# A change to a kernel

A Trainium2 kernel in raw Bass. Each change is traced through the code before it is run; then its result is given, and at the end why.

## The inputs

From the reference program:

~~~python
D_MODEL = 1024
BATCH = 1
SEQ = 256
DEPTH = 2
GRID_W = 64
CTX_LEN = 256
EPS = 1e-6
POOL_WINDOWS = (2, 4, 8, 16)
POOL_GROUPS = 4
POOL_GROUP_DIM = D_MODEL // 16
POOL_WIDTH = POOL_GROUPS * POOL_GROUP_DIM
SGU_CHUNK = 128
SGU_HEADS = 4
SGU_HEAD_DIM = D_MODEL // 16
SGU_WIDTH = SGU_HEADS * SGU_HEAD_DIM
NA_HEAD_DIM = 64
NA_HEADS = D_MODEL // 128
NA_WIDTH = NA_HEADS * NA_HEAD_DIM
NA_KH = 8
NA_KW = 16
ROPE_THETA = 10000.0
N_BRANCH = 3
D_FF = 4 * D_MODEL
P_END = POOL_WIDTH
U_END = P_END + SGU_WIDTH
VS_END = U_END + SGU_WIDTH
Q_END = VS_END + NA_WIDTH
K_END = Q_END + NA_WIDTH
V_END = K_END + NA_WIDTH
PROJ_COLS = V_END + N_BRANCH * D_MODEL
SPLIT_POINTS = (P_END, U_END, VS_END, Q_END, K_END, V_END)
N_MIXERS = 3
D_FF_2 = 4 * D_MODEL
NORM_EPS = 1e-6
ROPE_BASE = 10000.0
A_HEADS = 8
A_DQK = D_MODEL // (2 * A_HEADS)
A_DV = D_MODEL // A_HEADS
A_CHUNK = 128
A_IN = 2 * A_HEADS * A_DQK + A_HEADS * A_DV + D_MODEL + 4 * A_HEADS
SWA_HEADS = 16
def setup_inputs(seed=0):
    out = dict(first_inputs(seed))
    for name, value in second_inputs(seed + 1).items():
        if name != "x":
            out[name + "_2"] = value
    return out
def setup_inputs(seed=0):
    import zlib
    import numpy as np
    out = dict(_drawn_inputs(seed))
    spreads = {}
    factors = {'na_rpb': 7.042,
     'norm_mix_2': 6.592,
     'norm_ffn_2': 4.599,
     'mlstm_head_norm_2': 8.0,
     'swa_sink_2': 8.0,
     'final_norm_2': 2.797}
    for name, (base, spread) in spreads.items():
        noise = np.random.default_rng([zlib.crc32(name.encode()), seed]).standard_normal(out[name].shape)
        drawn = base * np.exp(spread * noise) if base else spread * noise
        out[name] = jnp.asarray(drawn.astype(out[name].dtype))
    for name, factor in factors.items():
        out[name] = (out[name] * factor).astype(out[name].dtype)
    return out
~~~

## The kernel

This version passes the check below. Parts that the changes do not touch are left out, as marked.

~~~python
from contextlib import ExitStack
import numpy as np
import concourse.bass as bass
from concourse import mybir
F32 = mybir.dt.float32
F32R = mybir.dt.float32r
ALU = mybir.AluOpType
ACT = mybir.ActivationFunctionType
AX_X = mybir.AxisListType.X
P = 128
D = 1024
KC = D // P
# ... lines 13 to 19 left out
HD = 64
# ... lines 21 to 43 left out
def make_plan():
# ... lines 45 to 58 left out
        ph = dict(kind=kind, norm=n["norm"], head=n["head"], x=n["x"], s=n["s"], u=n["u"], mu=n["mu"], **kw)
# ... lines 60 to 80 left out
        ph.update(steps=steps, end=n["u"])
# ... lines 82 to 99 left out
    for layer in range(4):
        block, l = layer // 2, layer % 2
        cols = ALL if l == 0 else LAT
# ... lines 103 to 141 left out
        phase("to_h", tiles=((0,) * 7 + (4,)) * 2, splits=16, mods=in_ff2, at=at2, spread=spread, src="ff", gate=5, name="ff2", **base)
# ... lines 143 to 148 left out
def build(nc, io):
    plan, bank_of, nth = make_plan()
    ctx = ExitStack()
    with ctx:
# ... lines 153 to 160 left out
        with nc.sbuf_tensor("hid", [P, 32, 512], F32) as hid:
# ... lines 162 to 169 left out
        with nc.sbuf_tensor("x0_h", [P, 4, 512], F32R) as x0_h, nc.sbuf_tensor("x0_l", [P, 4, 512], F32R) as x0_l:
# ... lines 171 to 212 left out
        win = hid[:, 4:8, :].rearrange("p a n -> p (a n)").rearrange("p (k g n) -> p k g n", k=2, g=4)
# ... lines 214 to 218 left out
        loge = hid[:, 0:8, :]
        hs = hid[:, 8:16, :]
# ... lines 221 to 251 left out
        s_xh = sem("input_rounded")
        s_xl = sem("input_split")
# ... lines 254 to 346 left out
        for ph in plan:
# ... lines 348 to 428 left out
        for ph in plan:
# ... lines 430 to 442 left out
        for ph in plan:
# ... lines 444 to 467 left out
        for ph in plan:
# ... lines 469 to 514 left out
        def hidden_pair(g):
            if g == 0:
                return x0_h[:, :, :], x0_l[:, :, :]
            return tuple(x[:, 4 * (g % 2):4 * (g % 2) + 4, :] for x in (a_h, a_l))
        def hidden_free(ph, g):
            return release[ph["steps"][max(g - 2, 0)]["s"] - (1 if g < 3 else 0)]
# ... lines 521 to 530 left out
        for ph in plan:
# ... lines 532 to 535 left out
        before = None
        for ph in plan:
# ... lines 538 to 553 left out
        def _(sp):
# ... lines 555 to 565 left out
            def load_cond(ph):
                if ph["name"] == "m_out":
                    sp.wait_ge(s_mpt, 4 * MH)
                else:
                    sp.wait_ge(s_xl, ph["x"])
# ... lines 571 to 606 left out
            for ph in plan:
                kind = ph["kind"]
                if kind == "load_ctx":
                    sp.wait_ge(s_xl, ph["x"])
# ... lines 611 to 633 left out
        def _(pe):
# ... lines 635 to 649 left out
            def fm(st, u, w, c, src, n, ks=range(KC), wait_input=None):
                out = bank(u)[:, 0:n]
                for k in ks:
                    if k == KC // 2:
                        second_half(st)
                    if wait_input is not None:
                        pe.wait_ge(s_xl, wait_input + k + 1)
# ... lines 657 to 676 left out
            def first_tiles(need, *tiles):
                ws = [tile(st) for st, _ in tiles]
                outs = [[bank(st["u"] + j)[:, 0:form.get("n", 256)] for j in range(st["units"])] for st, form in tiles]
                def chunk(i, k):
                    st, form = tiles[i]
                    kw = dict(skip_group_check=True)
                    pe.wait_ge(s_xh, need + k + 1)
# ... lines 684 to 689 left out
                    pe.wait_ge(s_xl, need + k + 1)
# ... lines 691 to 791 left out
            for ph in plan:
# ... lines 793 to 827 left out
                elif kind == "b1_in":
# ... lines 829 to 834 left out
                    for i, st in list(enumerate(steps))[1 + ph["l"]:]:
                        w, u = tile(st), st["u"]
                        if i == 5:
                            pe.wait_ge(s_xl, ph["x"])
# ... lines 839 to 951 left out
                elif kind == "to_h" and ph["src"] != "ff":
                    for i, st in enumerate(ph["steps"]):
# ... lines 954 to 956 left out
                        if ph["src"] == "m" and i == 0:
                            for ks in (range(0, 3), range(3, 8)):
                                if ks[0]:
                                    mean_square(MH - 1)
                                for k in ks:
                                    if k == KC // 2:
                                        second_half(st)
                                    pe.wait_ge(s_xl, ph["x"] - KC + k + 1)
# ... lines 965 to 976 left out
                elif kind == "to_h":
                    for i in range(2):
                        u = ph["steps"][8 * i + 7]["u"]
                        for kb in range(8):
# ... lines 981 to 983 left out
                            pe.wait_ge(s_xl, ph["x"] + g + 1)
                            for c in range(4):
                                out = (bank(u + c) if kb == 0 else PS[:, bank_of[u + c], :])[:, 0:cols]
                                for k in range(4):
                                    if k == 2:
                                        second_half(st)
                                    mm = product(out, [view4(x)[:, k, P * c:P * c + P] for x in w],
                                                 [x[:, k, 0:cols] for x in hidden_pair(g)], kb == 0 and k == 0,
# ... lines 992 to 1109 left out
                elif kind == "s_heads":
                    x0, p0 = ph["head"], ph["head"]
                    def pair_scores(v):
                        ch, qt = v // 2, v % 2
                        pe.wait_ge(s_rot, ch + 3)
                        if v >= 2:
                            pe.wait_ge(s_exp, x0 + v - 1)
# ... lines 1117 to 1125 left out
                    def pair_turn(v):
                        pe.wait_ge(s_probd, v + 1)
                        if v:
                            pe.wait_ge(s_pta, x0 + v)
# ... lines 1130 to 1134 left out
                    def pair_values(p):
                        pe.wait_ge(s_pta, x0 + 2 * p + 2)
# ... lines 1137 to 1170 left out
                    for v in range(16):
# ... lines 1172 to 1177 left out
                        if v == 15:
                            pe.wait_ge(s_exp, x0 + 16)
# ... lines 1180 to 1185 left out
        def _(act):
# ... lines 1187 to 1219 left out
            def round_hidden(ph, g):
# ... lines 1221 to 1224 left out
                if g:
                    act.wait_ge(*hidden_free(ph, g))
                nc.scalar.activation(hidden_pair(g)[0][:, :, 0:cols],
                                     hid[:, 4 * (g % 8):4 * (g % 8) + 4, 0:cols], ACT.Copy).then_inc(s_xh, 1)
            def rounded_norm(ph, j):
# ... lines 1230 to 1234 left out
                ins.then_inc(s_xh, 1)
# ... lines 1236 to 1243 left out
            for ph in plan:
# ... lines 1245 to 1316 left out
                elif kind == "ff1":
                    for i, st, u in steps_of(ph):
                        for c in range(2):
                            copy_unit(u + c, hid[:, 2 * i + c, 0:cols], slice(0, cols), ACT.Relu)
                        if i == 12:
                            round_hidden(ph, 0)
                elif kind == "to_h" and ph["src"] == "ff":
# ... lines 1324 to 1386 left out
                elif kind == "post":
                    def round_y(c):
# ... lines 1389 to 1392 left out
                        nc.scalar.activation((m_h if c < 4 else a_h)[:, c, 0:cols], yT[:, c, 0:cols], ACT.Copy,
                                             scale=0.5).then_inc(s_xh, 1)
# ... lines 1395 to 1432 left out
                elif kind == "m_heads":
# ... lines 1434 to 1469 left out
                    def round_out(hh):
                        act.wait_ge(s_hn, hh + 1)
                        nc.scalar.activation(m_h[:, hh, :], hs[:, hh, :], ACT.Copy).then_inc(s_xh, 1)
# ... lines 1473 to 1517 left out
                elif kind == "s_heads":
                    x0, p0 = ph["head"], ph["head"]
                    def pair_exps(v):
                        act.wait_ge(s_nm, x0 + v + 1)
                        if v >= 3:
                            act.wait_ge(s_tr, x0 + v - 2)
# ... lines 1524 to 1527 left out
                    def pair_turned(v):
                        p, qt = v // 2, v % 2
                        act.wait_ge(s_tr, x0 + v + 1)
# ... lines 1531 to 1550 left out
        def _(dve):
# ... lines 1552 to 1562 left out
            def split_w(n):
# ... lines 1564 to 1566 left out
                for i, c in enumerate(split_cols(n)):
# ... lines 1568 to 1570 left out
                    V.tensor_tensor(w_l[:, n % 2, c], ring[:, slot_of[split_raw[n]], c],
                                    w_h[:, n % 2, c].bitcast(F32), ALU.subtract).then_inc(s_wl, 1)
            def split_half(n, i):
# ... lines 1574 to 1576 left out
                V.tensor_tensor(w_l[:, n % 2, c], ring[:, slot_of[split_raw[n]], c],
                                w_h[:, n % 2, c].bitcast(F32), ALU.subtract).then_inc(s_wl, 1)
# ... lines 1579 to 1592 left out
                            dve.wait_ge(s_dve, last[v])
                        sc = silu[:, layer // 2, 4 * half + k, v:v + 1]
                        out = acc_of(key)[:, v, :]
                        if half == 0 and k == 0:
                            ins = V.tensor_scalar(out, w[:, k, :], sc, None, ALU.mult)
                        else:
                            ins = V.scalar_tensor_tensor(out=out, in0=w[:, k, :], scalar=sc, in1=out, op0=ALU.mult, op1=ALU.add)
                        if k == 3 and v == nv - 1:
                            ins.then_inc(s_mtile, 1)
                        else:
                            steps[0] += 1
                            last[v] = steps[0]
                            ins.then_inc(s_dve, 1)
            dotted = [0]
            def mod_dots(key, ks):
                layer, b, half = key
                nv = mod_vectors(key)
                w = raw_slot(dve, mod_raw[key]).rearrange("p (j k) -> p j k", j=2)
                if ks[0] == 0:
                    dve.wait_ge(s_cond, 16 * (2 if layer == 2 and 1 < b < 10 else 3 if layer > 1 else 1))
                    if half:
                        dve.wait_ge(s_mtile, mod_count[key] - 1)
                for i in range(2 * nv) if len(ks) == 4 else ks:
                    j, v = divmod(i, nv)
                    out = w[:, j, :]
                    if v < nv - 1:
                        out = dots
                        if dotted[0]:
                            dve.wait_ge(s_dve, dotted[0])
                    ins = V.tensor_tensor_reduce(out, w[:, j, :], cond[:, v, :], 1.0, 0.0, ALU.mult, ALU.add,
                                                 mod[:, layer % 2, 4 * b + 2 * half + j, v:v + 1])
                    if i == 2 * nv - 1:
                        ins.then_inc(s_mtile, 1)
                    elif v < nv - 1:
                        steps[0] += 1
                        dotted[0] = steps[0]
                        ins.then_inc(s_dve, 1)
            def mod_columns(st):
                if st["modu"] is None:
                    return
                layer, b, _ = st["modkey"]
                nv, mu = mod_vectors(st["modkey"]), st["modu"]
                if by_dots(st["modkey"]):
                    dve.wait_ge(s_mtile, mod_count[st["modkey"]])
                else:
                    dve.wait_ge(s_mcsum, summed[mu])
                m = mod[:, layer % 2, :, :]
                b0 = V_BMOD + 48 * layer + 4 * b
                sums = m[:, 4 * b:4 * b + 4, 0:nv]
                if st["modkey"] in by_pe:
                    src = PS[:, 2 + b // 2, 0:8].rearrange("p (c n) -> p c n", n=2)
                elif by_dots(st["modkey"]):
                    src = sums
                else:
                    for v in range(nv):
                        ins = V.tensor_reduce(sums[:, :, v], PS[:, 6 + v, :].rearrange("p (c n) -> p c n", n=P),
                                              AX_X, ALU.add)
                    step(ins)
                    src = sums
                ins = V.tensor_tensor(sums, src, vec[:, b0:b0 + 4].unsqueeze(2).broadcast_to([P, 4, nv]), ALU.add)
                if b in (3, 9):
                    which = 0 if b == 3 else 1
                    vg = (V_N1, V_N2)[which]
                    step(ins)
                    out = gain[:, which, :, 0:nv]
                    step(V.tensor_scalar(out, m[:, 24 * which + 8:24 * which + 16, 0:nv], 1.0, None, ALU.add))
                    ins = V.tensor_tensor(out, out, vec[:, vg + KC * layer:vg + KC * layer + KC]
                                          .unsqueeze(2).broadcast_to([P, KC, nv]), ALU.mult)
                ins.then_inc(s_mcol, 1)
            def steps_of(ph):
                for i, st in enumerate(ph["steps"]):
                    if split_before_mods(ph, st):
                        split_w(st["s"] + 1)
                    for key, ks in st["parts"] if not st["late"] else ():
                        last = [None, None] if ks[0] == 0 else last
                        mod_tile(key, st, last, ks)
                    split_w(st["s"] + 1)
                    yield i, st, st["u"]
                    if not st["late"]:
                        mod_columns(st)
# ... lines 1673 to 1678 stand in the diff
                cs = aux[:, A_ROPE:A_ROPE + 512].rearrange("p (s n) -> p s n", s=2)
                cos, sin = tiles_of(cs[:, 0, :]), tiles_of(cs[:, 1, :])
                if ph["block"] == 0 and c < 4:
                    cos, sin = cos[:, :, ::-1], sin[:, :, ::-1]
                x, tmp = tiles_of(rope_chunk(ph, c)), pt[:, 1, 0, 0:2, :]
                dve.wait_ge(s_unit, u + 1)
                V.tensor_tensor(tmp, tiles_of(PS[:, bank_of[u], 0:LAT]), sin, ALU.mult)
                step(V.tensor_tensor(x, x, cos, ALU.mult))
                V.tensor_tensor(x, x, tmp, ALU.add).then_inc(s_free[bank_of[u]], 1)
                wait_unit(dve, u)
            def sine_part(u, r):
                dve.wait_ge(s_unit, u + 1)
                if r >= 2:
                    dve.wait_ge(s_rot, r - 1)
                V.tensor_tensor(turned[:, r % 2, :], PS[:, bank_of[u], 0:LAT], aux[:, A_ROPE + LAT:A_ROPE + 2 * LAT],
                                ALU.mult).then_inc(s_free[bank_of[u]], 1)
            def weighted_square(c):
                x = h[:, c, 0:LAT]
                if c == KC - 1:
                    out, done = nrm[:, 0, 0:LAT], s_sq7
                else:
                    out, done = (weighted[c % 3] if c else ssum[:, 0:LAT]), s_wsq
                    if c >= 4:
                        dve.wait_ge(s_wadd, c - 3)
                V.scalar_tensor_tensor(out=out, in0=x, scalar=final_w[:, c:c + 1], in1=x, op0=ALU.mult, op1=ALU.mult
                                       ).then_inc(done, 1)
            def scaled(ph, j):
                k, parts = norm_item(ph, j)
                if j >= 2:
                    dve.wait_ge(s_xl, ph["x"] + j - 1)
                for s, c in parts:
                    ins = V.scalar_tensor_tensor(out=nrm[:, j % 2, c], in0=h[:, k, c],
                                                 scalar=gain[:, ph["which"], k, s:s + 1],
                                                 in1=rs[:, c], op0=ALU.mult, op1=ALU.mult)
                ins.then_inc(s_nrm, 1)
            def rest_norm(ph, j):
                k, parts = norm_item(ph, j)
                dve.wait_ge(s_xh, ph["x"] + j + 1)
                for s, c in parts:
                    ins = V.scalar_tensor_tensor(
                        out=a_l[:, k, c], in0=nrm[:, j % 2, c],
                        scalar=mod[:, ph["layer"] % 2, 24 * ph["which"] + k, s:s + 1],
                        in1=a_h[:, k, c].bitcast(F32), op0=ALU.add, op1=ALU.subtract)
                ins.then_inc(s_xl, 1)
            def context_norm(ph, chunks):
                for j in chunks[::2]:
                    scaled(ph, KC + j)
                    scaled(ph, KC + j + 1)
                    rest_norm(ph, KC + j)
                    rest_norm(ph, KC + j + 1)
            def normed_gate_input(ph):
                nt = ph["cols"] // P
                for tt in range(nt):
                    wait_unit(dve, ph["steps"][2]["u"] + tt)
                x = vs_tm[:, 0:nt, :]
                total, var, inv = (lnst[:, j, 0:nt] for j in range(3))
                sq = pt[:, 0, :, :, :].rearrange("p a b n -> p (a b n)").rearrange("p (t n) -> p t n", t=4)[:, 0:nt, :]
                step(V.tensor_reduce(total, x, AX_X, ALU.add))
                step(V.tensor_scalar(total, total, 1.0 / 256, None, ALU.mult))
                step(V.tensor_tensor(x, x, total.unsqueeze(2).broadcast_to([P, nt, 256]), ALU.subtract))
                step(V.tensor_tensor(sq, x, x, ALU.mult))
                step(V.tensor_reduce(var, sq, AX_X, ALU.add))
                V.tensor_scalar(var, var, 1.0 / 256, None, ALU.mult).then_inc(s_lnv, 1)
                dve.wait_ge(s_lns, ph["l"] + 1)
                V.tensor_tensor(x, x, inv.unsqueeze(2).broadcast_to([P, nt, 256]), ALU.mult).then_inc(s_sgu, 1)
            def small_unit(ph, u, what, c):
                if what == "rope":
                    rotate(ph, u, c)
                elif what == "pool":
                    copy_unit(u, pooled[:, c, 0:cols], slice(0, cols))
                elif what == "wp":
                    dve.wait_ge(s_unit, u + 1)
                    v = V_PS + 2 * ph["l"] + c
                    src, hi = PS[:, bank_of[u], 0:cols], m_h[:, c, 0:cols]
                    step(V.tensor_scalar(hi, src, vec[:, v:v + 1], None, ALU.mult))
                    V.scalar_tensor_tensor(out=m_l[:, c, 0:cols], in0=src, scalar=vec[:, v:v + 1],
                                           in1=hi.bitcast(F32), op0=ALU.mult, op1=ALU.subtract
                                           ).then_inc(s_free[bank_of[u]], 1)
                else:
                    dve.wait_ge(s_unit, u + 1)
                    x, hi = uT[:, c, 0:cols], m_h[:, 2 + c, 0:cols]
                    step(V.tensor_tensor(x, PS[:, bank_of[u], 0:cols], x, ALU.mult))
                    step(V.tensor_copy(hi, x))
                    V.tensor_tensor(m_l[:, 2 + c, 0:cols], x, hi.bitcast(F32), ALU.subtract
# ... lines 1763 to 1769 left out
            for ph in plan:
# ... lines 1771 to 1831 left out
                elif kind == "mix":
# ... lines 1833 to 1861 left out
                            dve.wait_ge(s_pv, x)
                        V.tensor_copy(pt[:, 0, 1, 0:nk // P, :],
                                      PS[:, 3, 0:nk].rearrange("p (k n) -> p k n", n=P)).then_inc(s_ptd, 1)
                    def out(i):
                        x = ph["head"] + i
                        pair, qs = unit_parts(ph, i)[:2]
                        dve.wait_ge(s_pv, x + 1)
                        src = PS[:, 7, 0:P][:, ::-1]
                        hi, lo = m_h[:, 4 + pair, qs], m_l[:, 4 + pair, qs]
                        step(V.tensor_copy(hi, src))
                        V.tensor_tensor(lo, src, hi.bitcast(F32), ALU.subtract).then_inc(s_o, 1)
                    def branches(g, c):
                        uu = tiles[3 * g + 2]["u"] + 2 * c
                        for b in range(2):
                            wait_unit(dve, tiles[3 * g + b]["u"] + c)
                            dve.wait_ge(s_unit, uu + b + 1)
                            gt = gate[:, 2 * b + c, 0:cols]
                            out = yT[:, 2 * g + c, 0:cols] if b == 0 else gt
                            V.scalar_tensor_tensor(out=out, in0=gt, scalar=1.0, in1=PS[:, bank_of[uu + b], 0:cols],
                                                   op0=ALU.add, op1=ALU.mult).then_inc(s_free[bank_of[uu + b]], 1)
                    if ph["l"] == 0:
                        dve.wait_ge(s_srs, 64)
                    rowmax(0)
                    inverse(0)
                    if per == 2:
                        split_w(s0 + 1)
                    for i in range(n):
                        g, r = divmod(i, per)
                        if i >= 1:
                            out(i - 1)
                        probs_t(i)
                        if i + 1 < n:
                            rowmax(i + 1)
                        if per == 4 and r == 0:
                            split_w(s0 + 3 * g + 1)
                        if r == per - 3 or (per == 2 and r == 0):
                            split_w(s0 + 3 * g + 2)
                        if i + 1 < n:
                            inverse(i + 1)
                        if r == per - 2:
                            branches(g, 0)
                            split_w(s0 + 3 * g + 3)
                            branches(g, 1)
                        if per == 2 and r == 1:
                            split_w(s0 + 3 * g + 4)
                    split_w(s0 + 13)
                    out(n - 1)
                elif kind == "post":
                    def rest_y(c):
                        dve.wait_ge(s_xh, ph["x"] + c + 1)
                        hi, lo = ((m_h, m_l) if c < 4 else (a_h, a_l))
                        V.scalar_tensor_tensor(out=lo[:, c, 0:cols], in0=yT[:, c, 0:cols], scalar=0.5,
                                               in1=hi[:, c, 0:cols].bitcast(F32), op0=ALU.mult, op1=ALU.subtract
                                               ).then_inc(s_xl, 1)
                    def gate_unit(c):
                        return ph["steps"][c // 2 - 1]["u"] + c % 2 if c >= 2 else ph["u"] - 2 + c
                    for i, st, u in steps_of(ph):
                        if i == 4:
                            rest_y(0)
                            rest_y(1)
                        for j in range(4 if i >= 3 else 0):
                            c = 4 * (i - 3) + j
                            wait_unit(dve, gate_unit(c))
                            dve.wait_ge(s_unit, u + j + 1)
                            gt, y = gate_a[:, c, 0:cols], yT[:, c, 0:cols]
                            V.scalar_tensor_tensor(out=gt, in0=gt, scalar=1.0, in1=PS[:, bank_of[u + j], 0:cols],
                                                   op0=ALU.add, op1=ALU.mult).then_inc(s_free[bank_of[u + j]], 1)
                            if c >= 4:
                                wait_unit(dve, u + j)
                                dve.wait_ge(s_ys, KC * ph["l"] + c + 1)
                                V.tensor_tensor(y, y, gt, ALU.add).then_inc(s_y47, 1)
                                rest_y(c - 2)
                    rest_y(6)
                    rest_y(7)
                elif kind == "to_h":
                    dve.wait_ge(s_mcol, mod_unit_of[ph["layer"], 2 * ph["gate"] + 1] + 1)
                    if ph["src"] == "m":
                        dve.wait_ge(s_hfin, KC)
                    if ph["src"] == "ff" and ph["layer"] == 1:
                        fin = vec[:, V_FIN:V_FIN + KC]
# ... lines 1942 to 1947 stand in the diff
                            for s, cc in segs(cols):
                                ins = V.scalar_tensor_tensor(
                                    out=h[:, c, cc], in0=PS[:, bank_of[u + j], cc],
                                    scalar=mod[:, ph["layer"] % 2, 8 * ph["gate"] + c, s:s + 1],
                                    in1=h[:, c, cc], op0=ALU.mult, op1=ALU.add)
                            ins.then_inc(s_free[bank_of[u + j]], 1)
                            if ph["src"] == "ff" and ph["layer"] == 1:
                                wait_unit(dve, u + j)
                                weighted_square(c)
                            elif c == KC - 1:
                                wait_unit(dve, u + j)
                                V.tensor_tensor(nrm[:, 0, 0:cols], h[:, c, 0:cols], h[:, c, 0:cols], ALU.mult
                                                ).then_inc(s_sq7, 1)
                            if st["late"]:
                                key = st["parts"][-1][0]
                                last = [None, None] if j == 0 else last
                                mod_tile(key, st, last, range(j, j + 1))
                elif kind == "ff1":
                    for _ in steps_of(ph):
                        pass
                elif kind == "m_in":
                    def scan_rows(d):
                        wait_unit(dve, ph["u"])
                        li, lf, B = G[:, 2 * d, :], G[:, 2 * d + 1, :], Bc[:, d, :]
                        dve.wait_ge(s_ga, d + 1)
                        step(V.tensor_scalar(lf, lf, 0.0, None, ALU.min))
                        step(V.tensor_tensor(lf, lf, B, ALU.subtract))
                        if d == 0:
                            parts = (slice(LAT, ALL), slice(0, LAT))
                            last = (slice(ALL - 1, ALL), None)
                        else:
                            parts = (slice(ALL - 1, LAT - 1, -1), slice(LAT - 1, None, -1))
                            last = (slice(LAT, LAT + 1), None)
                        ini = 0.0
                        for pr, la in zip(parts, last):
                            step(V.tensor_tensor_scan(B[:, pr], one_row[:, pr], lf[:, pr], ini, ALU.mult, ALU.add))
                            ini = None if la is None else B[:, la]
                        step(V.tensor_tensor(li, li, B, ALU.subtract))
                        M = lf
                        ini = 0.0
                        for pr, la in zip(parts, last):
                            step(V.tensor_tensor_scan(M[:, pr], li[:, pr], li[:, pr], ini, ALU.max, ALU.max))
                            ini = None if la is None else M[:, la]
                        ins = V.tensor_tensor(B, B, M, ALU.add)
                        if d == 1:
                            ins.then_inc(s_gd, 1)
                        else:
                            step(ins)
                    def gate_columns():
                        dve.wait_ge(s_cols, 1)
                        src = PS[:, 5, :].rearrange("p (w t g n) -> p w t g n", w=2, t=4, g=2, n=32)
                        for what in range(2):
                            for d in range(2):
                                ins = V.tensor_scalar(tm[:, what, :, :, d], src[:, what, :, d, 0:MH],
                                                      -1.0 if what == 0 else 1.0, None, ALU.mult)
                        ins.then_inc(s_tm, 1)
                    for i, st, u in steps_of(ph):
                        if i == 0:
                            step(V.memset(one_row, 1.0))
                        if i in (1, 2):
                            scan_rows(i - 1)
                        for j in range(st["units"] if i == 5 else 0):
                            copy_unit(u + j, mv[:, j, 0:256], slice(0, 256))
                            if j == 1:
                                gate_columns()
                elif kind == "m_heads":
                    wait_units(dve, u)
                    def normed(hh):
                        dve.wait_ge(s_mroot, hh + 1)
                        V.scalar_tensor_tensor(out=hs[:, hh, :], in0=hs[:, hh, :],
                                               scalar=vec[:, V_HN + hh:V_HN + hh + 1], in1=logs[:, hh % 2, :],
                                               op0=ALU.mult, op1=ALU.mult).then_inc(s_hn, 1)
                    def exponent(hh):
                        dve.wait_ge(s_mlog, hh + 1)
                        x = logs[:, hh % 2, :]
                        V.scalar_tensor_tensor(out=x, in0=loge[:, hh, :], scalar=2.0, in1=x,
                                               op0=ALU.mult, op1=ALU.add).then_inc(s_mexp, 1)
                    def rest_out(hh):
                        rest_x(ph["x"] + hh, m_l[:, hh, :], hs[:, hh, :], m_h[:, hh, :])
                    n = 4 * MH
                    dve.wait_ge(s_tm, 1)
                    for b in range(n):
# ... lines 2030 to 2033 left out
                        x0, x1 = mbuf(b)[:, 0, 0:nk], mbuf(b)[:, 1, 0:nk]
                        dve.wait_ge(s_qk, b + 1)
                        for d, x in enumerate((x0, x1)):
# ... lines 2037 to 2050 left out
                        V.scalar_tensor_tensor(out=x0, in0=x1, scalar=rc[:, 1:2], in1=x0, op0=ALU.mult, op1=ALU.add
# ... lines 2052 to 2085 left out
                elif kind == "s_heads":
                    x0, p0 = ph["head"], ph["head"]
                    def pair_max(v):
                        m = nmax[:, v % 4, :]
                        dve.wait_ge(s_sc, x0 + v + 1)
# ... lines 2091 to 2094 left out
                    def pair_inverse(v):
                        r = rsum[:, v % 4, :]
                        dve.wait_ge(s_exp, x0 + v + 1)
                        step(V.tensor_tensor(r, r, esink[:, v % 4, :], ALU.add))
                        V.reciprocal(rinv[:, v % 4, :], r).then_inc(s_rinv, 1)
                        dve.wait_ge(s_rinv, v + 1)
                        for a in range(2):
                            y = probs(v)[:, a, :]
                            ins = V.tensor_scalar(y, y, rinv[:, v % 4, a:a + 1], None, ALU.mult)
                        ins.then_inc(s_probd, 1)
                    def pair_out(p):
                        dve.wait_ge(s_pv, p0 + p + 1)
                        src, hi = PS[:, 1, 0:LAT], m_h[:, p, 0:LAT]
                        step(V.tensor_copy(hi, src))
                        V.tensor_tensor(m_l[:, p, 0:LAT], src, hi.bitcast(F32), ALU.subtract).then_inc(s_o, 1)
                    pair_max(0)
                    pair_max(1)
                    pair_inverse(0)
                    for v in range(16):
                        if 2 <= v < 6:
                            st = ph["steps"][0]
                            sine_part(st["u"] + v, rotation(st["extra"][v - 2][1]))
                        if v + 2 < 16:
                            pair_max(v + 2)
                        if v + 1 < 16:
                            pair_inverse(v + 1)
                        if v % 2 == 0 and v:
                            pair_out(v // 2 - 1)
                        if v in (4, 6):
                            split_half(ph["s"] + 1, v // 2 - 2)
                        if v in (8, 10):
                            split_half(ph["s"] + 2, v // 2 - 4)
                    pair_out(7)
        @block.gpsimd
        def _(pool):
            pool.wait_ge(s_const, CONST)
            pool.wait_ge(s_ctxld, 32)
            steps = [0]
            squared = []
            def square(ph, k):
                if ph["squares"] == "joined":
                    if 0 < k < KC - 1:
                        pool.wait_ge(s_wsq, k + 1)
                        if k > 1:
                            pool.wait_ge(s_wadd, k - 1)
                        x = ssum[:, 0:LAT]
                        nc.gpsimd.tensor_tensor(x, x, weighted[k % 3], ALU.add
                                                ).then_inc(s_wadd if k < KC - 2 else s_sq, 1)
                elif ph["squares"] == "layer" and k < KC - 1:
                    wait_unit(pool, ph["hunits"][k])
                    add_square(k, slice(0, ph["width"]), s_sq if k == KC - 2 else None)
            def final_latents(ph):
                lat = [h[:, k, 0:LAT] for k in range(KC)]
                def step(ins):
                    steps[0] += 1
                    ins.then_inc(s_pool, 1)
                    pool.wait_ge(s_pool, steps[0])
                pool.wait_ge(s_xl, ph["x"])
                step(nc.gpsimd.tensor_tensor(fin_sum, lat[0], lat[0], ALU.mult))
                for k in range(1, KC):
                    step(nc.gpsimd.tensor_tensor(fin_sq[k % 2], lat[k], lat[k], ALU.mult))
                    ins = nc.gpsimd.tensor_tensor(fin_sum, fin_sum, fin_sq[k % 2], ALU.add)
                    if k < KC - 1:
                        step(ins)
                    else:
                        ins.then_inc(s_fsum, 1)
                pool.wait_ge(s_frs, 1)
                for x in lat:
                    ins = nc.gpsimd.tensor_tensor(x, x, fin_rs, ALU.mult)
                step(ins)
                for k, x in enumerate(lat):
                    nc.gpsimd.tensor_scalar(x, x, vec[:, V_FIN + k:V_FIN + k + 1], None, ALU.mult).then_inc(s_hfin, 1)
            def add_square(k, c, last=None):
                x = h[:, k, c]
                if k == 0:
                    steps[0] += 1
                    nc.gpsimd.tensor_tensor(ssum[:, c], x, x, ALU.mult).then_inc(s_pool, 1)
                    return
                steps[0] += 1
                nc.gpsimd.tensor_tensor(sqb[:, k % 2, c], x, x, ALU.mult).then_inc(s_pool, 1)
                pool.wait_ge(s_pool, steps[0])
                ins = nc.gpsimd.tensor_tensor(ssum[:, c], ssum[:, c], sqb[:, k % 2, c], ALU.add)
                if last is None:
                    steps[0] += 1
# ... lines 2179 to 2193 stand in the diff
                if kind == "norm":
                    for k in range(KC):
                        if k not in squared:
                            square(ph, k)
                    squared.clear()
                elif kind == "ff1":
                    for i in range(32):
                        wait_unit(pool, ph["steps"][i // 2]["u"] + i % 2)
# ... lines 2202 to 2211 stand in the diff
                                pool.wait_ge(*release[ph["steps"][0]["s"]])
                            add_square(g - 1, slice(LAT, ALL), s_sqctx if g == KC else None)
                        if 10 <= g < 14:
                            square(plan[plan.index(ph) + (1 if ph["layer"] == 3 else 2)], g - 10)
                            squared.append(g - 10)
                elif kind == "mix":
                    n = len(ph["heads"])
                    lat0, per = n - 8, n // 4
                    def mask_bias(i):
                        pair, qt = (i - lat0) // 2, (i - lat0) % 2
                        if i >= lat0 + 2:
                            pool.wait_ge(s_nm, ph["head"] + i - 1)
                        c = slice(LAT * qt, LAT * qt + LAT)
                        for a in range(2):
                            window = windows[:, 2 * pair + a, :]
                            shifted = bass.AP(window.tensor, window.offset + 2 * RPB_W * (1 - qt),
                                              [list(window.ap[0]), [RPB_W, 4], [1, GRID]])
                            ins = nc.gpsimd.tensor_tensor(
                                bias[:, a, c].rearrange("p (i c) -> p i c", i=4), shifted,
                                aux[:, A_MASK + LAT * qt:A_MASK + LAT * qt + LAT].rearrange("p (i c) -> p i c", i=4), ALU.add)
                        ins.then_inc(s_bias, 1)
                    def add_sgu(c):
                        wait_unit(pool, ph["steps"][3 * (c // 2) + 2]["u"] + 2 * (c % 2) + 1)
                        y = yT[:, c, 0:cols]
                        nc.gpsimd.tensor_tensor(y, y, gate[:, 2 + c % 2, 0:cols], ALU.add).then_inc(s_ys, 1)
                    pool.wait_ge(s_mcol, ph["mu"])
                    pool.wait_ge(s_aux, AUX_LANDED[ph["layer"]])
                    pool.wait_ge(s_winld, 32 * (ph["l"] + 1))
                    mask_bias(lat0)
                    mask_bias(lat0 + 1)
                    for i in range(-1, n):
                        if lat0 + 2 <= i + 3 < n:
                            mask_bias(i + 3)
                        if i >= 0 and i % per == per - 2:
                            add_sgu(2 * (i // per))
                            add_sgu(2 * (i // per) + 1)
                elif kind == "post":
                    for c in range(4):
                        wait_unit(pool, ph["steps"][3]["u"] + c)
                        pool.wait_ge(s_ys, KC * ph["l"] + c + 1)
                        y = yT[:, c, 0:cols]
                        nc.gpsimd.tensor_tensor(y, y, gate_a[:, c, 0:cols], ALU.add).then_inc(s_y03, 1)
                elif kind == "m_in":
                    final_latents(ph)
                elif kind in ("s_in", "s_heads"):
                    pool.wait_ge(s_aux, AUX_LANDED[3])
                    for st in ph["steps"]:
                        for e, (_, c) in enumerate(st["extra"]):
                            r, x = rotation(c), rope_chunk(ph, c)
                            wait_unit(pool, st["u"] + st["units"] + e)
                            steps[0] += 1
                            nc.gpsimd.tensor_tensor(x, x, aux[:, A_ROPE:A_ROPE + LAT], ALU.mult).then_inc(s_pool, 1)
                            pool.wait_ge(s_pool, steps[0])
                            nc.gpsimd.tensor_tensor(x, x, turned[:, r % 2, :], ALU.add).then_inc(s_rot, 1)
                elif kind == "m_heads":
                    mask = aux[:, A_MF:A_MF + 1024].rearrange("p (d q n) -> p d q n", d=2, q=2)
                    def args(b):
                        hh, qt = b // 4, b % 4
                        c0 = 0 if qt < 2 else LAT
                        if qt == 0:
                            pool.wait_ge(s_rows[hh % 2], 16 * (hh // 2 + 1))
                        if b >= 3:
                            pool.wait_ge(s_mt, b - 2)
                        nc.gpsimd.tensor_tensor(mbuf(b)[:, :, 0:LAT], decay_rows[hh % 2][:, :, c0:c0 + LAT],
                                                mask[:, :, qt % 2, :], ALU.add).then_inc(s_D, 1)
                    def square_out(hh):
                        pool.wait_ge(s_mo, hh + 1)
                        if hh >= 2:
                            pool.wait_ge(s_mms, hh - 1)
                        nc.gpsimd.tensor_tensor(spare[:, hh % 2, :], hs[:, hh, :], hs[:, hh, :], ALU.mult
                                                ).then_inc(s_msq, 1)
                    n = 4 * MH
                    pool.wait_ge(s_tm, 1)
                    pool.wait_ge(s_aux, AUX_LANDED[2])
                    pool.wait_ge(s_dec, 16)
                    args(0)
                    args(1)
                    for b in range(n):
                        if b + 2 < n:
                            args(b + 2)
# ... lines 2292 to 2294 left out
def shape_constants():
# ... lines 2296 to 2299 left out
    for base in (0, HD):
        for j in range(HD // 2):
            lo, hi = base + 2 * j, base + 2 * j + 1
            rot[hi, 0, lo] = -1.0
            rot[lo, 0, hi] = 1.0
            lo, hi = base + j, base + j + HD // 2
            rot[hi, 1, lo] = -1.0
            rot[lo, 1, hi] = 1.0
# ... lines 2308 to 2326 left out
    for g, w in enumerate((2, 4, 8, 16)):
        lo, hi = np.clip(t - w // 2, 0, LAT), np.clip(t + w - w // 2, 0, LAT)
        inside = (t[:, None] >= lo[None, :]) & (t[:, None] < hi[None, :])
        win[g] = np.where(inside, 1.0 / (hi - lo)[None, :].astype(np.float32), 0.0) - np.eye(LAT)
# ... lines 2331 to 2380 left out
~~~

## The check

Each version is built for the chip and then run in the instruction-level simulator with its race detector on. The run must end, and the outputs must be finite and agree with the reference within bounds. A version can fail by a data race, a semaphore race, a deadlock, NaN or inf, wrong values, a read of memory that it has not written, or a refusal by the build. The simulator fills memory that was never written with NaN and refuses most reads of bytes that still belong to an earlier tile.

## Change 1, to the kernel above

~~~diff
--- before.py
+++ after.py
@@ -1673,6 +1673,15 @@
             def rest_x(n, lo, x, hi):
                 dve.wait_ge(s_xh, n + 1)
                 V.tensor_tensor(lo, x, hi.bitcast(F32), ALU.subtract).then_inc(s_xl, 1)
+            def rest_hidden(ph, g):
+                cols = ph["cols"]
+                dve.wait_ge(s_xh, ph["x"] + g + 1)
+                dve.wait_ge(*hidden_free(ph, g))
+                if g == 1:
+                    dve.wait_ge(s_xl, ph["x"] + 1)
+                hi, lo = (x[:, :, 0:cols] for x in hidden_pair(g))
+                V.tensor_tensor(lo, hid[:, 4 * (g % 8):4 * (g % 8) + 4, 0:cols], hi.bitcast(F32), ALU.subtract
+                                ).then_inc(s_xl, 1)
             def rotate(ph, u, c):
                 def tiles_of(y):
                     return y.rearrange("p (q n) -> p q n", n=P)
@@ -1942,6 +1951,8 @@
                         step(V.tensor_tensor(final_w[:, :], fin, fin, ALU.mult))
                         step(V.tensor_scalar(final_w[:, :], final_w[:, :], EPS, None, ALU.add))
                     for i, st, u in steps_of(ph):
+                        if ph["src"] == "ff" and i + 1 < 16:
+                            rest_hidden(ph, i + 1)
                         for j in range(st["units"]):
                             c = (2 * i + j) if ph["src"] != "ff" else 4 * (i // 8) + j
                             dve.wait_ge(s_unit, u + j + 1)
@@ -2179,15 +2190,11 @@
                     ins.then_inc(s_pool, 1)
                 else:
                     ins.then_inc(last, 1)
-            def rest_hidden(ph, g):
-                x0 = ph["x"]
+            def first_rest_hidden(ph):
                 cols = ph["cols"]
-                pool.wait_ge(s_xh, x0 + g + 1)
-                if g:
-                    pool.wait_ge(*hidden_free(ph, g))
-                hi, lo = (x[:, :, 0:cols] for x in hidden_pair(g))
-                nc.gpsimd.tensor_tensor(lo, hid[:, 4 * (g % 8):4 * (g % 8) + 4, 0:cols],
-                                        hi.bitcast(F32), ALU.subtract).then_inc(s_xl, 1)
+                pool.wait_ge(s_xh, ph["x"] + 1)
+                hi, lo = (x[:, :, 0:cols] for x in hidden_pair(0))
+                nc.gpsimd.tensor_tensor(lo, hid[:, 0:4, 0:cols], hi.bitcast(F32), ALU.subtract).then_inc(s_xl, 1)
             for ph in plan:
                 kind, u = ph["kind"], ph["u"]
                 cols = ph.get("cols")
@@ -2202,10 +2209,9 @@
                         x = hid[:, i, 0:cols]
                         nc.gpsimd.tensor_tensor(x, x, x, ALU.mult).then_inc(s_ff, 1)
                         if i == 27:
-                            rest_hidden(ph, 0)
+                            first_rest_hidden(ph)
                 elif kind == "to_h" and ph["src"] == "ff":
                     for g in range(1, 16):
-                        rest_hidden(ph, g)
                         if ph["layer"] == 1 and g < 9:
                             if g == 1:
                                 pool.wait_ge(s_ctxld, 48)
~~~

### Trace

1. Hunks in order.
   - Hunk 1 adds `rest_hidden(ph, g)` on the Vector queue. It waits on `s_xh`, on `hidden_free`, and for g = 1 on `s_xl`. It reads `hid` and the high half, writes the low half, and increments `s_xl`.
   - Hunk 2 calls it with g = i + 1 in each of the first 15 steps of the "ff" `to_h`, before the units.
   - Hunk 3 reduces the Pool helper to g = 0 (`x0_l`, `hid[:, 0:4]`).
   - Hunk 4 renames the call at i == 27 of ff1 and drops the Pool call for g = 1..15. The context squares and early squares stay on Pool.

2. Coverage. PE waits `s_xl` at `ph["x"] + g + 1` for every group. Pool supplies g = 0. The Vector loop supplies g = 1 at i = 0, g = 8 at i = 7, and g = 15 at i = 14. At i = 15 the guard `i + 1 < 16` stops it. That is 16 increments per phase, as before, so every later value of `ph["x"]` still holds.

3. Which queue increments `s_xl`. Could the Vector increment for g = 1 overtake Pool's for g = 0, so that PE's wait for x + 1 is met by the wrong one? `if g == 1: dve.wait_ge(s_xl, ph["x"] + 1)` stands before the instruction. All earlier increments total x, so x + 1 needs Pool's. Groups 2..15 follow on one queue, and VectorE is strict FIFO by the Trainium skill's PSUM page. Pool's next increment, in the next ff1, sits behind `s_xh`. That ACT work follows PE work which waited for this phase's last `s_xl` value. The mix of writers is ordered at both ends.

4. Low buffer reuse. `hidden_pair(g)` gives half 4:8 of `a_l` for odd g and half 0:4 for even g from 2 on. `hidden_free` gives:
   - g = 1: `release[steps[0]["s"] - 1]`, the last ff1 tile.
   - g = 2: the same tile, since max(0, 0) = 0 and 1 is subtracted.
   - g = 3: `release[steps[1]["s"]]`, the PE reader of g = 1's half.
   - g = 8: step 6, the reader of g = 6.
   - g = 15: step 13, the reader of g = 13.

   Each overwrite follows the last PE read of that half. Earlier Vector writes of `a_l` by `rest_norm` also lie behind the ff1 release, because PE consumed them first.

5. The new Vector reads. Is `hid` finished when Vector reads it? It is written by ACT and then squared in place by Pool, with `s_ff`. ACT's `round_hidden` reads the same slice and then increments `s_xh`. Vector waits `ph["x"] + g + 1` on it. ACT's own wait on `s_ff` is in left-out lines 1221 to 1224, but ACT needs exactly those bytes, and the slice expression is identical for both readers. The read is therefore ordered through ACT. The high half is written by that same ACT instruction. ACT's overwrite of it for g + 2 waits for PE to finish g, and PE waited for Vector's `s_xl` increment first.

6. Later overwrites of `hid` (among them `win`, `loge`, `hs`, the next ff1). For g = 9 Vector reads `hid[:, 4:8]`, which is `win`'s region. Pool read the same bytes earlier and signalled only `s_xl`. The increment now comes from Vector with the same count, so any wait on it protects the new reader too. The load of the windows is left out. No printed Pool instruction after the loop depended on queue order for `hid`, and Pool's `m_in` work starts with `pool.wait_ge(s_xl, ph["x"])`.

7. Deadlock, PE against Vector. At trip i the Vector queue holds `split_w(s_i + 1)`, `rest_hidden(i + 1)`, then units. PE step i needs split s_i and group i, both issued in trip i - 1 (group 0 comes from Pool in ff1).
   - i = 0: Vector waits for `s_xl` x + 1, which needs Pool at ff1's i == 27. That depends on ff1 units and ACT's `round_hidden(ph, 0)`, and no later Vector instruction is needed.
   - i = 7: it waits for release of step 6, then g = 8 is written, then four units wait for PE step 7. PE step 7 already has group 7 and its weights.
   - i = 14: it waits for step 13, while PE can run step 14.
   
   None of these waits turns back on itself.

8. Modulation work. `mod_tile` for trip i now stands in front of group i + 1, and `mod_columns(st)` in front of group i + 2. Could PE need group i + 2 before producing `s_mcsum` for trip i? PE step i + 2 already needed `split_w` number s_i + 2, which `steps_of` issues after trip i's `mod_columns`, so that dependence is old. If a step here had both `split_before_mods` and a `mod_tile` of its own ahead of the units, PE step i + 1 would newly depend on `mod_tile(i)`. That tile reads a raw slot whose load PE step i + 1 would have to release to make a cycle, and the slot bookkeeping is left out. The printed lines show raw weights consumed by the Vector splits themselves, which gives no cycle. At a late step the late parts come in the loop over the units, behind the place where `rest_hidden` is called.

9. ACT placement. Vector at i = 7 needs ACT's group 8 before draining four units. If ACT waited first for Vector to drain those units there would be a cycle, but lines 1324 on are left out. The printed `round_hidden` waits only on `hidden_free` (step 6), the unseen head aside.

10. Pool after losing its waits. For layer 1, g = 1 keeps `s_ctxld` 48 and `release[steps[0]["s"]]` ahead of the first `add_square`. The squares for k = 0..7 then run without pacing. In `add_square`, the product waits for `steps[0]`, which also covers the previous add, so `sqb[k % 2]` is safe. The old pacing by steps 1..6 guarded nothing seen in `ssum` or `sqb`, because the columns are LAT:ALL while `weighted_square` writes 0:LAT.

11. Early squares at g = 10..13. The joined form waits `s_wsq` k + 1. The layer form starts with `wait_unit(pool, ph["hunits"][k])`, so an early Pool arrives and waits for the Vector update of `h`. On the Vector side, c = 4 needs `s_wadd` 1. That comes from Pool's k = 1, which needs only c = 0 and c = 1 of step 7. Both directions advance.

12. Operand legality. The new `V.tensor_tensor` has two SBUF inputs and an SBUF output, all starting at partition 0, shape [P, 4, cols]. The high half is bitcast to F32 and the low one is F32R, as in `rest_norm`. Starting in the same quadrant avoids the Vector hang rule. The subtraction is unchanged in value.

13. Weighing. No fault is certain or visible. The residual risk is in left-out ACT order and raw-slot bookkeeping. The riskiest new access is the Vector write of `a_l` for g = 3 and above, closed by `dve.wait_ge(*hidden_free(ph, g))`. The riskiest new increment is g = 1's, closed by the `s_xl` wait. The forecast is a pass.

Verdict before the run: it passes the check (chance of passing: 88 in 100).

### Result

The version passed the check. It also gave the right result on a Trainium2 chip.

## Why change 1 passed

A near version failed with a semaphore race:

~~~text
SemaphoreRace: DVE (I-18659) increments semaphore 115:input_split from 25 to 26 and is not ordered after PE (I-3971)'s wait for it >= 25, which can be met by Pool (I-22117) (incremented it to 25) and also by this update: on hardware the wait may pass after either.
~~~

From that version to this one:

~~~diff
--- before.py
+++ after.py
@@ -1678,4 +1678,6 @@
                 dve.wait_ge(s_xh, ph["x"] + g + 1)
                 dve.wait_ge(*hidden_free(ph, g))
+                if g == 1:
+                    dve.wait_ge(s_xl, ph["x"] + 1)
                 hi, lo = (x[:, :, 0:cols] for x in hidden_pair(g))
                 V.tensor_tensor(lo, hid[:, 4 * (g % 8):4 * (g % 8) + 4, 0:cols], hi.bitcast(F32), ALU.subtract
~~~

The risky point is that `s_xl` gets two writers. In "ff" `to_h`, Pool raises it for group 0 from ff1, and Vector raises it for groups 1 to 15. Vector's other waits for g = 1 are `s_xh` at `ph["x"] + 2` and `hidden_free`, which is the release of the last ff1 tile. Neither says that Pool's subtraction for group 0 has finished. Two lines keep it right: `if g == 1:` and `dve.wait_ge(s_xl, ph["x"] + 1)`. With `ph["x"]` earlier increments, that value cannot be reached without Pool's increment. Groups 2 to 15 come later on the same Vector queue.

The near version lacks exactly these two lines. Its message has PE's wait for `>= 25`, met by Pool, "and also by this update" from DVE. With `ph["x"]` = 24, this is `pe.wait_ge(s_xl, ph["x"] + g + 1)` at g = 0. If Vector came first, PE could read `x0_l` before Pool had written it.

The rule comes from the message: an increment must not be able to meet a wait meant for another queue's increment unless it is ordered after that wait or after the increments that the wait counts. The 16 increments per phase keep later bases unchanged. The run passed in the simulator, and the result was also right on a chip.

The trace in hindsight. Step 3 decided it: it names Vector overtaking Pool on `s_xl` and closes it with the g = 1 wait, which is the very pair in the near version's message. Step 10 is wrong in its detail: it has the product wait in `add_square`, but the printed wait on `steps[0]` stands after the product and before the add. `sqb[k % 2]` is still safe, because the wait in turn k - 1 already covers the add of turn k - 2, the last reader of that half. Recounted: groups 1 to 15 from Vector plus group 0 from Pool make 16; g = 3, 8 and 15 wait on steps 1, 6 and 13; joined c = 4 needs `s_wadd` 1. Steps 5, 8 and 9 leaned on left-out lines: ACT's wait on `s_ff`, the raw-slot bookkeeping and ACT's place for the group 8 rounding. Step 6 also left open the load of the windows. The pass settles these for this build: no deadlock or race was reported.

To carry over. When part of a series of increments on one semaphore moves to another queue, find the first increment of the new writer and check for a wait that puts it after the old writer's last one, or after the waits that count that one, since waits on other semaphores and on buffer releases may not do so.
